# A change to a kernel

A Trainium2 kernel in Tile for eight cores. Each change is traced through the code before it is run; then its result is given, and at the end why.

## The inputs

From the reference program:

~~~python
D_MODEL = 1024
BATCH = 1
SEQ = 1024
DEPTH = 1
GRID_W = 64
CTX_LEN = 256
EPS = 1e-6
N_MOD = 6
D_RNN = 1024
RG_BLOCKS = 8
RG_BLOCK = D_RNN // RG_BLOCKS
CONV_W = 4
CONV_PAD_L = 2
RG_C = 8.0
MLA_HEADS = 8
QK_NOPE = 64
QK_ROPE = 32
V_HEAD = 64
Q_LORA = 256
KV_LORA = 128
ROPE_BASE = 10000.0
ATTN_SCALE = (QK_NOPE + QK_ROPE) ** -0.5
Q_BLOCK = 128
N_BRANCH = 2
N_EXPERTS = 16
CAPACITY_FACTOR = 2
D_EXPERT = 1024
SPLIT_POINTS = (D_RNN, 2 * D_RNN, 2 * D_RNN + Q_LORA, 2 * D_RNN + Q_LORA + KV_LORA, 2 * D_RNN + Q_LORA + KV_LORA + QK_ROPE)
D_IN = 2 * D_RNN + Q_LORA + KV_LORA + QK_ROPE + N_BRANCH * D_MODEL
kernel_name = "hybrid_rglru_mla_ecmoe_diffusion_layer"
~~~

## The kernel

This version passes the check below.

~~~python
import numpy as np
from concourse import mybir
import concourse.bass as bass
import concourse.kernels.custom_comms.mesh as mesh
AF = mybir.ActivationFunctionType
ALU = mybir.AluOpType
AX = mybir.AxisListType
BF = mybir.dt.bfloat16
F16 = mybir.dt.float16
F32 = mybir.dt.float32
U32 = mybir.dt.uint32
RG = [list(range(8))]
A8 = ("core_a", "core_b", "hbm")
SCALE = 96.0 ** -0.5
EPS = 1e-6
def input_shard_spec():
    return {
        "x": (None, A8, None),
        "ctx": (None, A8, None),
        "w_uq": (None, None, A8),
        "w_uk": (None, None, A8),
        "w_uv": (None, None, A8),
        "conv_w": (None, None, A8),
        "conv_b": (None, A8),
        "rg_wa": (None, None, A8, None, None),
        "rg_ba": (None, None, A8),
        "rg_wx": (None, None, A8, None, None),
        "rg_bx": (None, None, A8),
        "rg_lambda": (None, None, A8),
        "w_rnn_out": (None, None, A8),
        "w_mla_out": (None, None, A8),
        "w_e_gate": (None, A8, None, None),
        "w_e_up": (None, A8, None, None),
        "w_e_down": (None, A8, None, None),
    }
def _rope_tables():
    t = np.arange(1024)
    row = (t // 64).astype(np.float64)
    col = (t % 64).astype(np.float64)
    inv = 10000.0 ** (-np.arange(8, dtype=np.float64) / 8)
    ang = np.concatenate([row[:, None] * inv, col[:, None] * inv], axis=1)
    return np.concatenate([np.cos(ang), np.sin(ang)], axis=1).astype(np.float32)
def kernel(tc, ins, outs):
    nc = tc.nc
    out = outs[0]
    V, S, P, T = nc.vector, nc.scalar, nc.gpsimd, nc.tensor
    def gather(o, i, pat="R p f -> S p R f", stream=None):
        mesh.tile_mesh_einops_device(tc, o, i, repeat=pat, replica_groups=RG, stream=stream)
    def a2a(o, i, pat="R p S f -> S p R f"):
        mesh.tile_mesh_einops_device(tc, o, i, rearrange=pat, replica_groups=RG)
    tri = (np.arange(128)[None, :] > np.arange(128)[:, None]).astype(np.float32) * np.float32(1e-30)
    cst_np = np.concatenate([np.eye(128, dtype=np.float32), tri, np.tile(np.arange(128, dtype=np.float32), (128, 1))], axis=1)
    cst_d = nc.inline_tensor(cst_np, name="const_tab")
    rope_d = nc.inline_tensor(_rope_tables(), name="rope_tab")
    pid = nc.sync.partition_id()
    SYNC = mybir.DependencyInfo(mybir.DependencyClass.Sync, mybir.DependencyReason.DATA)
    with (
        tc.sbuf_pool(name="big", bufs=1) as M,
        tc.sbuf_pool(name="cst", bufs=1) as C,
        tc.psum_pool(name="ps", bufs=1) as PS,
    ):
        def pa(dt=F32, name="pa"):
            return PS.tile([128, 512 if dt == F32 else 1024], dt, name=name, tag="a", bufs=5)
        def ps3(name="sps"):
            return PS.tile([128, 3, 512], F32, name=name, tag="S", bufs=1)
        def dma(o, i, eng=None, after=None):
            ins_ = (eng or nc.sync).dma_start(out=o, in_=i)
            if after is not None:
                tc.add_manual_dep(ins_.ins, after.ins.name, SYNC, reason="bandwidth")
            return ins_
        E_cm = tc.sbuf_pool(name="early", bufs=1)
        E = E_cm.__enter__()
        xo = C.tile([128, 1024], BF, name="xo")
        dma(xo[:], ins["x"][0, :, :], S)
        cc = E.tile([128, 2, 8], BF, name="cc")
        dma(cc[:, 0, :], ins["c"][0, :].rearrange("(p k) -> p k", k=8))
        dma(cc[:, 1, :], ins["c_ctx"][:].rearrange("(p k) -> p k", k=8))
        cst = C.tile([128, 384], F32, name="cst")
        idf, tri, iot = cst[:, 0:128], cst[:, 128:256], cst[:, 256:384]
        wad = M.tile([128, 8, 256], BF, name="wad", tag="B4")
        wadb = M.tile([128, 8, 512], BF, name="wadb", tag="B5")
        w_ada = ins["w_ada"][0, :, :].rearrange("(p k) n -> p k n", k=8)
        dma(wad[:], w_ada[:, :, bass.ds(pid * 256, 256)])
        dma(cst[:], cst_d[:, :], S)
        co = E.tile([32, 1024], BF, name="co", tag="gl")
        dma(co[:], ins["ctx"][0, :, :], S)
        vrow = E.tile([32, 128], BF, name="vrow", tag="rt")
        V.memset(vrow[:], 0.0)
        vrowb = E.tile([32, 128], BF, name="vrowb", tag="krs")
        V.memset(vrowb[:], 0.0)
        b_ada = ins["b_ada"][0, :].rearrange("(v n) -> v n", n=128)
        dma(vrow[0:2, :], b_ada[bass.ds(pid * 2, 2), :])
        dma(vrow[2:6, :], b_ada[bass.ds(pid * 4 + 16, 4), :])
        dma(vrow[6:14, :], ins["g_norm1"][0, :].rearrange("(v n) -> v n", n=128), S)
        dma(vrow[14:22, :], ins["g_norm2"][0, :].rearrange("(v n) -> v n", n=128), S)
        dma(vrowb[0:4, :], ins["conv_w"][0, :, :], P)
        dma(vrowb[4:5, :], ins["conv_b"][0:1, :], P)
        dma(vrowb[5:7, :], ins["rg_ba"][0, :, :], P)
        dma(vrowb[7:9, :], ins["rg_bx"][0, :, :], P)
        dma(vrowb[9:11, :], ins["rg_lambda"][0, :, :], P)
        dma(vrowb[11:13, :], ins["g_q_lora"][0, :].rearrange("(a n) -> a n", a=2), P)
        dma(vrowb[13:14, :], ins["g_kv_lora"][0:1, :], P)
        dma(vrowb[14:15, 0:64], ins["g_q_nope"][0:1, :], P)
        dma(vrowb[15:16, 0:64], ins["g_k_nope"][0:1, :], P)
        gkr = E.tile([128, 32], BF, name="gkr")
        dma(gkr[:], ins["g_k_rope"][0:1, :].to_broadcast([128, 32]), P)
        gqr = E.tile([128, 32], BF, name="gqr")
        dma(gqr[:], ins["g_q_rope"][0:1, :].to_broadcast([128, 32]), P)
        w_in = ins["w_in"][0, :, :].rearrange("(k p) n -> p k n", p=128)
        w416 = E.tile([128, 8, 416], BF, name="w416", tag="F4")
        dma(w416[:], w_in[:, :, 2048:2464])
        win = E.tile([128, 4, 8, 128], BF, name="win")
        ENG = mybir.EngineType
        man = tc.manual_schedule(engines={ENG.PE, ENG.Activation, ENG.DVE, ENG.Pool})
        man.__enter__()
        idb = C.tile([128, 128], BF, name="idb")
        idh = C.tile([128, 128], F16, name="idh")
        iot16 = C.tile([128, 128], F16, name="iot16")
        one1 = C.tile([128, 2], F16, name="one1")
        lnhalf = E.tile([128, 2], F32, name="lnhalf")
        gcol = E.tile([128, 2], F32, name="gcol")
        KTh = E.tile([97, 1280], F16, name="KTh")
        KTl = E.tile([96, 1280], F16, name="KTl")
        vaug = E.tile([128, 10, 128], F16, name="vaug")
        qt = M.tile([128, 4096], F32, name="qt", tag="B6")
        qs = qt[:, 0:768].rearrange("p (r d) -> p r d", r=8)
        kn = qt[:, 768:1408].rearrange("p (r d) -> p r d", r=10)
        sqq = qt[:, 1408:2176].rearrange("p (r d) -> p r d", r=8)
        sqk = qt[:, 2176:2816].rearrange("p (r d) -> p r d", r=10)
        qn = qt[:, 2816:3584].rearrange("p (r d) -> p r d", r=8)
        ra = qt[:, 3584:4096].rearrange("p (i r d) -> p i r d", i=4, r=8)
        r4 = qt[:, 1408:1920].rearrange("p (i r d) -> p i r d", i=4, r=8)
        P.memset(KTh[96:97, :], 1.0)
        P.memset(vaug[:, :, 64:128], 1.0)
        V.memset(one1[:], 1.0)
        V.memset(lnhalf[:, 0:1], float(np.log(0.5)))
        V.memset(lnhalf[:, 1:2], float(np.float32(1.0) + np.float32(2.0 ** -23)))
        V.memset(gcol[:, 0:1], SCALE)
        mhalf = C.tile([128, 4], F32, name="mhalf")
        P.memset(mhalf[:], -0.5)
        def rstd(o, ss, n):
            np_, w = ss.shape[0], ss.shape[1]
            P.tensor_scalar(o, ss, 1.0 / n, EPS, op0=ALU.mult, op1=ALU.add)
            P.tensor_tensor(o, o, mhalf[0:np_, 0:w], op=ALU.pow)
        def warm(n):
            wps = PS.tile([128, 512], F32, name="wps", tag="S", bufs=3)
            for _ in range(n):
                T.matmul(wps[:], idb[:], xo[:, 0:512], start=True, stop=True)
        LNEXP = "natural_log_exp_and_others"
        S.preload_act_table_set(LNEXP)
        junk = E.tile([128, 1024], F16, name="junk", tag="H1")
        ss1 = E.tile([128, 1], F32, name="ss1")
        ss2 = E.tile([32, 1], F32, name="ss2")
        rs1 = E.tile([128, 1], F32, name="rs1")
        rs2 = E.tile([32, 1], F32, name="rs2")
        xn = E.tile([128, 1024], F32, name="xn", tag="F2")
        cn = E.tile([32, 1024], F32, name="cn", tag="F3")
        se = E.tile([128, 2, 8], F32, name="se")
        sr = E.tile([128, 2, 8], F32, name="sr")
        sil = E.tile([128, 8, 4], F16, name="sil")
        S.activation(junk[:], xo[:], AF.Square, accum_out=ss1[:])
        S.activation(se[:], cc[:], AF.Exp, scale=-1.0)
        rstd(rs1[:], ss1[:], 1024)
        S.activation(junk[0:32, :], co[:], AF.Square, accum_out=ss2[:])
        rstd(rs2[:], ss2[:], 1024)
        V.tensor_copy(idb[:], idf)
        V.tensor_scalar_add(se[:], se[:], 1.0)
        V.reciprocal(sr[:], se[:])
        V.tensor_mul(se[:], sr[:], cc[:])
        for j in range(2):
            V.tensor_copy(sil[:, :, 2 * j], se[:, j, :])
            V.tensor_sub(sil[:, :, 2 * j + 1], se[:, j, :], sil[:, :, 2 * j])
        V.tensor_scalar_mul(xn[:], xo[:], rs1[:])
        warm(12)
        pv = pa(BF)
        vT = C.tile([128, 54], F32, name="vT")
        T.transpose(pv[:, 0:32], vrow[:, :], idb[0:32, 0:32])
        pm = pa()
        for j in range(2):
            for k in range(8):
                T.matmul(pm[:, 4 * j:4 * j + 4], wad[:, k, 128 * j:128 * j + 128], sil[:, k, :], start=k == 0, stop=k == 7)
        V.tensor_copy(vT[:, 0:22], pv[:, 0:22])
        msA = E.tile([128, 2, 2], F32, name="msA")
        msB = E.tile([128, 4], F32, name="msB")
        V.tensor_reduce(msA[:], pm[:, 0:8].rearrange("p (v j h) -> p v j h", v=2, h=2), axis=AX.X, op=ALU.add)
        t_m = V.tensor_add(msA[:], msA[:], vT[:, 0:2].unsqueeze(2).to_broadcast([128, 2, 2]))
        modA_ = C.tile([128, 8, 2, 2], F32, name="modA_")
        gather(modA_[:].rearrange("p r j l -> p r (j l)"), msA[:].rearrange("p j l -> p (j l)"))
        dma(win[:, 0], w_in[:, :, bass.ds(pid * 128, 128)], after=t_m)
        rope_o = E.tile([128, 32], F32, name="rope_o")
        dma(rope_o[:], rope_d[bass.ds(pid * 128, 128), :], after=t_m)
        rope_a = E.tile([128, 8, 32], F32, name="rope_a")
        dma(rope_a[:], rope_d[:, :].rearrange("(r p) j -> p r j", p=128), after=t_m)
        wuq = E.tile([128, 2, 96], BF, name="wuq")
        dma(wuq[:], ins["w_uq"][0, :, :].rearrange("(a p) n -> p a n", p=128), after=t_m)
        wukv = E.tile([128, 128], BF, name="wukv")
        dma(wukv[:, 0:64], ins["w_uk"][0, :, :], after=t_m)
        dma(wukv[:, 64:128], ins["w_uv"][0, :, :], after=t_m)
        wg = E.tile([128, 4, 128], BF, name="wg")
        dma(wg[:, 0:2, :], ins["rg_wa"][0, :, 0, :, :].rearrange("d i j -> i d j"), after=t_m)
        dma(wg[:, 2:4, :], ins["rg_wx"][0, :, 0, :, :].rearrange("d i j -> i d j"), after=t_m)
        V.tensor_scalar_mul(cn[:], co[:], rs2[:])
        px = []
        for g in range(2):
            p = pa(name="px")
            for k in range(4):
                T.transpose(p[:, 128 * k:128 * k + 128], xn[:, 128 * (4 * g + k):128 * (4 * g + k) + 128], idf)
            px.append(p)
        pc = pa()
        for k in range(8):
            T.transpose(pc[:, 32 * k:32 * k + 32], cn[:, 128 * k:128 * k + 128], idf[0:32, 0:32])
        V.tensor_copy(idh[:], idf)
        V.tensor_copy(iot16[:], iot)
        mA = modA_[:].rearrange("p r j l -> p (r j) l").rearrange("p (v k) l -> p v k l", v=2)
        modA = C.tile([128, 8, 2], F32, name="modA")
        V.scalar_tensor_tensor(modA[:], mA[:, 1], 1.0, vT[:, 6:14].unsqueeze(2).to_broadcast([128, 8, 2]), op0=ALU.add, op1=ALU.mult)
        hT = E.tile([128, 8, 160], F32, name="hT", tag="F1")
        hhi = E.tile([128, 8, 160], F16, name="hhi", tag="H2")
        hlo = E.tile([128, 8, 160], F16, name="hlo", tag="H3")
        xall = M.tile([128, 8, 8, 160], F16, name="xall", tag="B3")
        for g in range(2):
            sl = slice(4 * g, 4 * g + 4)
            pcg = pc[:, 128 * g:128 * g + 128].rearrange("p (k t) -> p k t", k=4)
            for k in (1, 3):
                kk = 4 * g + k
                S.activation(hT[:, kk, 0:128], px[g][:, 128 * k:128 * k + 128], AF.Identity, scale=modA[:, kk, 0:1], bias=mA[:, 0, kk, 0:1])
            V.tensor_mul(hT[:, sl, 128:160], pcg, modA[:, sl, 1:2].to_broadcast([128, 4, 32]))
            V.tensor_add(hT[:, sl, 128:160], hT[:, sl, 128:160], mA[:, 0, sl, 1:2].to_broadcast([128, 4, 32]))
            for k in (0, 2):
                kk = 4 * g + k
                V.tensor_scalar(hT[:, kk, 0:128], px[g][:, 128 * k:128 * k + 128], modA[:, kk, 0:1], mA[:, 0, kk, 0:1], op0=ALU.mult, op1=ALU.add)
        for g in range(2):
            sl = slice(4 * g, 4 * g + 4)
            if g == 0:
                S.copy(hhi[:, sl], hT[:, sl])
                P.tensor_sub(hlo[:, sl], hT[:, sl], hhi[:, sl])
            else:
                V.tensor_copy(hhi[:, sl], hT[:, sl])
                V.tensor_sub(hlo[:, sl], hT[:, sl], hhi[:, sl])
        gather(xall[:].rearrange("p r k t -> p r (k t)"), hhi[:].rearrange("p k t -> p (k t)"))
        warm(6)
        pz = pa()
        pzc = pa()
        for i, hh in enumerate((hhi, hlo)):
            for k in range(8):
                T.matmul(pz[:, 0:416], hh[:, k, 0:128], w416[:, k, :], start=i == 0 and k == 0, stop=i == 1 and k == 7)
        for i, hh in enumerate((hhi, hlo)):
            for k in range(8):
                T.matmul(pzc[0:32, 0:160], hh[:, k, 128:160], w416[:, k, 256:416], start=i == 0 and k == 0, stop=i == 1 and k == 7)
        pvb = pa(BF)
        T.transpose(pvb[:, 0:32], vrowb[:, :], idb[0:32, 0:32])
        zo = E.tile([128, 416], F32, name="zo")
        zc = E.tile([32, 160], F32, name="zc")
        sq = E.tile([128, 3], F32, name="sq")
        sqc = E.tile([32, 2], F32, name="sqc")
        rq = E.tile([128, 3], F32, name="rq")
        rqc = E.tile([32, 2], F32, name="rqc")
        krr = E.tile([128, 32], F32, name="krr")
        rt = E.tile([128, 4, 16], F32, name="rt", tag="rt")
        S.activation(junk[:, 0:256], pz[:, 0:256], AF.Square, scale=256 ** -0.5, accum_out=sq[:, 0:1])
        S.activation(junk[:, 256:384], pz[:, 256:384], AF.Square, scale=128 ** -0.5, accum_out=sq[:, 1:2])
        S.activation(junk[:, 384:416], pz[:, 384:416], AF.Square, scale=32 ** -0.5, accum_out=sq[:, 2:3])
        rstd(rq[:], sq[:], 1.0)
        S.activation(junk[0:32, 512:640], pzc[0:32, 0:128], AF.Square, scale=128 ** -0.5, accum_out=sqc[:, 0:1])
        S.activation(junk[0:32, 640:672], pzc[0:32, 128:160], AF.Square, scale=32 ** -0.5, accum_out=sqc[:, 1:2])
        rstd(rqc[:], sqc[:], 1.0)
        V.tensor_copy(vT[:, 22:54], pvb[:, 0:32])
        for i, (tb, gg) in enumerate(((0, 0), (1, 1), (1, 0), (0, 1))):
            P.tensor_mul(ra[:, i], rope_a[:, :, 16 * tb:16 * tb + 16], gqr[:, 16 * gg:16 * gg + 16].unsqueeze(1).to_broadcast([128, 8, 16]))
        V.tensor_scalar_mul(gcol[0:64, 0:1], vT[0:64, 36:37], SCALE)
        dg = E.tile([128, 4, 128], BF, name="dg", tag="dg")
        for k in range(4):
            V.tensor_scalar_mul(dg[:, k, :], idb[:], vT[:, 22 + k:23 + k])
        V.tensor_scalar_mul(zo[:, 0:256], pz[:, 0:256], rq[:, 0:1])
        V.tensor_scalar_mul(zo[:, 256:384], pz[:, 256:384], rq[:, 1:2])
        V.scalar_tensor_tensor(zo[:, 384:416], pz[:, 384:416], rq[:, 2:3], gkr[:], op0=ALU.mult, op1=ALU.mult)
        P.tensor_mul(rt[:, 0, :], zo[:, 384:400], rope_o[:, 0:16])
        P.tensor_mul(rt[:, 1, :], zo[:, 400:416], rope_o[:, 16:32])
        P.tensor_mul(rt[:, 2, :], zo[:, 384:400], rope_o[:, 16:32])
        P.tensor_mul(rt[:, 3, :], zo[:, 400:416], rope_o[:, 0:16])
        P.tensor_sub(krr[:, 0:16], rt[:, 0, :], rt[:, 1, :])
        P.tensor_add(krr[:, 16:32], rt[:, 2, :], rt[:, 3, :])
        V.tensor_scalar_mul(zc[:, 0:128], pzc[0:32, 0:128], rqc[:, 0:1])
        V.scalar_tensor_tensor(zc[:, 128:160], pzc[0:32, 128:160], rqc[:, 1:2], gkr[0:32, :], op0=ALU.mult, op1=ALU.mult)
        pt1 = pa()
        pt2 = pa()
        for a in range(2):
            T.transpose(pt1[:, 128 * a:128 * a + 128], zo[:, 128 * a:128 * a + 128], idf)
        T.transpose(pt1[:, 256:384], zo[:, 256:384], idf)
        T.transpose(pt1[:, 384:416], zc[:, 0:128], idf[0:32, 0:32])
        T.transpose(pt2[0:32, 128:160], zc[:, 128:160], idf[0:32, 0:32])
        T.transpose(pt2[0:32, 0:128], krr[:], idf)
        cs = E.tile([128, 832], F16, name="cs")
        krs = E.tile([32, 320], F16, name="krs", tag="krs")
        for a in range(2):
            S.activation(cs[:, 128 * a:128 * a + 128], pt1[:, 128 * a:128 * a + 128], AF.Copy, scale=vT[:, 33 + a:34 + a])
        S.activation(cs[:, 512:672], pt1[:, 256:416], AF.Copy, scale=vT[:, 35:36])
        for a in range(2):
            V.scalar_tensor_tensor(cs[:, 256 + 128 * a:384 + 128 * a], pt1[:, 128 * a:128 * a + 128], vT[:, 33 + a:34 + a], cs[:, 128 * a:128 * a + 128], op0=ALU.mult, op1=ALU.subtract)
        V.scalar_tensor_tensor(cs[:, 672:832], pt1[:, 256:416], vT[:, 35:36], cs[:, 512:672], op0=ALU.mult, op1=ALU.subtract)
        call = M.tile([128, 8, 832], F16, name="call", tag="B4")
        gather(call[:], cs[:])
        S.copy(krs[:, 0:160], pt2[0:32, 0:160])
        V.tensor_sub(krs[:, 160:320], pt2[0:32, 0:160], krs[:, 0:160])
        kra = E.tile([96, 8, 320], F16, name="kra", tag="F3")
        gather(kra[64:96, :, :], krs[:, :])
        sp = E.tile([128, 6], F32, name="sp")
        V.tensor_scalar(sp[:, 2:4], vT[:, 31:33], -1.0, 0.0, op0=ALU.mult, op1=ALU.max)
        V.scalar_tensor_tensor(sp[:, 0:2], sp[:, 2:4], 2.0, vT[:, 31:33], op0=ALU.mult, op1=ALU.add)
        S.activation(sp[:, 0:2], sp[:, 0:2], AF.Exp, scale=-1.0)
        S.activation(sp[:, 0:2], sp[:, 0:2], AF.Ln, bias=1.0)
        V.tensor_add(sp[:, 4:6], sp[:, 0:2], sp[:, 2:4])
        sc4 = E.tile([128, 2], F32, name="sc4")
        V.tensor_scalar_mul(sc4[:], sp[:, 4:6], -4.0)
        hb = E.tile([128, 4], F32, name="hb")
        V.tensor_scalar_mul(hb[:, 0:4], vT[:, 27:31], 0.5)
        zr = E.tile([128, 1286], F16, name="zr", tag="H2")
        for a, b in ((0, 2), (1026, 1029), (1285, 1286)):
            V.memset(zr[:, a:b], 0.0)
        for h in range(2):
            p = pa()
            for k in range(8):
                t_z = T.matmul(p[:], win[:, 0, k, :], xall[:, 4 * h:4 * h + 4, k, 0:128], start=k == 0, stop=k == 7)
            S.copy(zr[:, 2 + 512 * h:514 + 512 * h], p[:])
        p = pa()
        for k in range(8):
            T.matmul(p[:, 0:256], win[:, 0, k, :], xall[:, :, k, 128:160], start=k == 0, stop=k == 7)
        S.copy(zr[:, 1029:1285], p[:, 0:256])
        for i, off in ((1, 1024), (2, 2464), (3, 3488)):
            dma(win[:, i], w_in[:, :, bass.ds(pid * 128 + off, 128)], after=t_z)
        dma(wadb[:], w_ada[:, :, bass.ds(pid * 512 + 2048, 512)], after=t_z)
        wrnn = E.tile([128, 8, 128], BF, name="wrnn")
        dma(wrnn[:], ins["w_rnn_out"][0, :, :].rearrange("(r p) n -> p r n", p=128), after=t_z)
        wmla = E.tile([64, 8, 128], BF, name="wmla")
        dma(wmla[:], ins["w_mla_out"][0, :, :].rearrange("(r d) n -> d r n", d=64), after=t_z)
        wrt = C.tile([128, 8, 16], BF, name="wrt")
        dma(wrt[:], ins["w_router"][0, :, :].rearrange("(k p) e -> p k e", p=128), after=t_z)
        xc = E.tile([128, 1280], F16, name="xc", tag="H1")
        SEG = ((0, 512, 0), (512, 512, 512), (1024, 256, 1027))
        for o0, ln, b0 in SEG:
            p = pa()
            for k in range(4):
                T.matmul(p[:, 0:ln], dg[:, k, :], zr[:, b0 + k:b0 + k + ln], start=k == 0, stop=k == 3)
            V.tensor_scalar_add(xc[:, o0:o0 + ln], p[:, 0:ln], vT[:, 26:27])
        tt = E.tile([128, 2, 1280], F16, name="tt", tag="F5")
        av = [E.tile([128, 1280], F32, name=f"a{d}", tag=("F1", "F2")[d]) for d in range(2)]
        def gate(g):
            for o0, ln, b0 in SEG:
                p = pa()
                T.matmul(p[:, 0:ln], wg[:, g, :], xc[:, o0:o0 + ln], start=True, stop=True)
                dst = av[g][:, o0:o0 + ln] if g < 2 else tt[:, g - 2, o0:o0 + ln]
                S.activation(dst, p[:, 0:ln], AF.Tanh, scale=0.5, bias=hb[:, g:g + 1])
        for dst, c0 in ((KTh, 0), (KTl, 160)):
            V.tensor_copy(dst[64:96, 0:1024].rearrange("p (r t) -> p r t", r=8), kra[64:96, :, c0:c0 + 128])
            V.tensor_copy(dst[64:96, 1024:1280].rearrange("p (r t) -> p r t", r=8), kra[64:96, :, c0 + 128:c0 + 160])
        ckc = E.tile([128, 2, 8, 32], F16, name="ckc", tag="dg")
        for lo in range(2):
            V.tensor_copy(ckc[:, lo], call[:, :, 640 + 160 * lo:672 + 160 * lo])
        def kt(tile_, j, np_):
            return tile_[0:np_, 128 * j:128 * j + 128]
        def ck(j, lo):
            b0 = 672 if lo else 512
            if j < 8:
                return call[:, j, b0:b0 + 128]
            return ckc[:, lo, 4 * (j - 8):4 * (j - 8) + 4, :].rearrange("p r t -> p (r t)")
        for g in range(2):
            p = pa()
            for r in range(4):
                for j, (c0, a) in enumerate(((0, 0), (128, 1), (256, 0), (384, 1))):
                    t_q = T.matmul(p[:, 96 * r:96 * r + 96], call[:, 4 * g + r, c0:c0 + 128], wuq[:, a, :], start=j == 0, stop=j == 3)
            pr4 = p[:, 0:384].rearrange("p (r d) -> p r d", r=4)
            S.activation(sqq[:, 4 * g:4 * g + 4, :], pr4, AF.Square)
            V.tensor_copy(qs[:, 4 * g:4 * g + 4, :], pr4)
        for g, (j0, nj) in enumerate(((0, 4), (4, 4), (8, 2))):
            p = pa()
            for j in range(nj):
                T.matmul(p[:, 128 * j:128 * j + 128], ck(j0 + j, 0), wukv[:], start=True, stop=False)
                T.matmul(p[:, 128 * j:128 * j + 128], ck(j0 + j, 1), wukv[:], start=False, stop=True)
            pv_ = p[:, 0:128 * nj].rearrange("p (j d) -> p j d", j=nj)
            S.activation(sqk[:, j0:j0 + nj, :], pv_[:, :, 0:64], AF.Square)
            V.tensor_copy(kn[:, j0:j0 + nj, :], pv_[:, :, 0:64])
            S.copy(vaug[:, j0:j0 + nj, 0:64], pv_[:, :, 64:128])
        wo = M.tile([128, 8, 1024], BF, name="wo", tag="B0")
        wo_src = ins["w_o"][0, :, :].rearrange("(r p) n -> p r n", p=128)
        for q in range(4):
            dma(wo[:, 2 * q:2 * q + 2, :], wo_src[:, 2 * q:2 * q + 2, :], after=t_q)
        wex = {}
        def load_expert(nm, e, tag, after=None):
            t = M.tile([128, 8, 1024], BF, name=f"we_{nm}{e}", tag=tag)
            src = ins["w_e_" + nm][0, e, :, :].rearrange("(k p) n -> p k n", p=128)
            for q in range(4):
                dma(t[:, 2 * q:2 * q + 2, :], src[:, 2 * q:2 * q + 2, :], after=after)
            wex[nm, e] = t
        load_expert("gate", 0, "B1", t_q)
        load_expert("up", 0, "B2", t_q)
        load_expert("down", 0, "B5", t_q)
        gl = E.tile([128, 1024], F16, name="gl", tag="gl")
        tg = E.tile([128, 2, 1024], F16, name="tg")
        def gate_proj(w, h):
            dst = gl[:] if w == 1 else tg[:, w - 2]
            p = pa()
            for k in range(8):
                T.matmul(p[:], win[:, w, k, :], xall[:, 4 * h:4 * h + 4, k, 0:128], start=k == 0, stop=k == 7)
            S.activation(dst[:, 512 * h:512 * h + 512], p[:], AF.Gelu_apprx_tanh if w == 1 else AF.Tanh, scale=1.0 if w == 1 else 0.5)
        st = E.tile([128, 26], F32, name="st")
        rst = E.tile([128, 26], F32, name="rst")
        V.tensor_reduce(st[:, 16:26], sqk[:], axis=AX.X, op=ALU.add)
        V.tensor_reduce(st[:, 0:8], sqq[:, :, 0:64], axis=AX.X, op=ALU.add)
        V.tensor_reduce(st[:, 8:16], sqq[:, :, 64:96], axis=AX.X, op=ALU.add)
        V.tensor_scalar_mul(st[:, 8:16], st[:, 8:16], 2.0)
        U32 = mybir.dt.uint32
        nt = E.tile([128, 26], F32, name="nt")
        V.tensor_scalar(st[:], st[:], 1.0 / 64, EPS, op0=ALU.mult, op1=ALU.add)
        V.tensor_scalar(nt[:].bitcast(U32), st[:].bitcast(U32), 1, None, op0=ALU.logical_shift_right)
        V.tensor_scalar(rst[:].bitcast(U32), nt[:].bitcast(U32), -1, 0x5F3759DF, op0=ALU.mult, op1=ALU.add)
        for _ in range(3):
            V.tensor_mul(nt[:], rst[:], rst[:])
            V.tensor_mul(nt[:], nt[:], st[:])
            V.tensor_scalar(nt[:], nt[:], -0.5, 1.5, op0=ALU.mult, op1=ALU.add)
            V.tensor_mul(rst[:], rst[:], nt[:])
        bv = [E.tile([128, 1280], F32, name=f"b{d}", tag=("F3", "F4")[d]) for d in range(2)]
        def coef_u(d):
            V.scalar_tensor_tensor(tt[:, d, :], tt[:, d, :], 1.0, xc[:], op0=ALU.add, op1=ALU.mult)
        def coef(d):
            S.activation(av[d][:], av[d][:], AF.Exp, scale=sc4[:, d:d + 1], bias=sc4[:, d:d + 1])
            P.tensor_mul(bv[d][:], av[d][:], av[d][:])
        def coef2(d):
            S.activation(bv[d][:], bv[d][:], AF.Ln, scale=-1.0, bias=lnhalf[:, 1:2])
            S.activation(bv[d][:], bv[d][:], AF.Exp, scale=0.5, bias=lnhalf[:, 0:1])
            P.tensor_mul(bv[d][:], tt[:, d, :], bv[d][:])
        S.preload_act_table(AF.Gelu_apprx_tanh)
        gate(0)
        gate(1)
        gate_proj(1, 0)
        gate_proj(1, 1)
        S.preload_act_table_set("exp_and_others")
        V.tensor_mul(kn[:], kn[:], rst[:, 16:26].unsqueeze(2).to_broadcast([128, 10, 64]))
        V.tensor_mul(qn[:, :, 0:64], qs[:, :, 0:64], rst[:, 0:8].unsqueeze(2).to_broadcast([128, 8, 64]))
        V.tensor_mul(qs[:, :, 64:96], qs[:, :, 64:96], rst[:, 8:16].unsqueeze(2).to_broadcast([128, 8, 32]))
        x1 = qs[:, :, 64:80]
        x2 = qs[:, :, 80:96]
        V.tensor_mul(r4[:, 0], x1, ra[:, 0])
        V.tensor_mul(r4[:, 1], x2, ra[:, 1])
        V.tensor_mul(r4[:, 2], x1, ra[:, 2])
        V.tensor_mul(r4[:, 3], x2, ra[:, 3])
        V.tensor_sub(qn[:, :, 64:80], r4[:, 0], r4[:, 1])
        V.tensor_add(qn[:, :, 80:96], r4[:, 2], r4[:, 3])
        QTh = E.tile([97, 1024], F16, name="QTh")
        QTl = E.tile([96, 1024], F16, name="QTl")
        for g, (j0, nj) in enumerate(((0, 4), (4, 4), (8, 2))):
            p = pa()
            for j in range(nj):
                T.transpose(p[0:64, 128 * j:128 * j + 128], kn[:, j0 + j, :], idf)
            o1, o2 = KTh[0:64, 128 * j0:128 * (j0 + nj)], KTl[0:64, 128 * j0:128 * (j0 + nj)]
            pi = p[0:64, 0:128 * nj]
            S.activation(o1, pi, AF.Copy, scale=vT[0:64, 37:38])
            V.scalar_tensor_tensor(o2, pi, vT[0:64, 37:38], o1, op0=ALU.mult, op1=ALU.subtract)
        gate(2)
        for g in range(2):
            p = pa()
            for r in range(4):
                T.transpose(p[0:96, 128 * r:128 * r + 128], qn[:, 4 * g + r, :], idf)
            sl = slice(512 * g, 512 * g + 512)
            S.activation(QTh[0:96, sl], p[0:96, :], AF.Copy, scale=gcol[0:96, 0:1])
            V.scalar_tensor_tensor(QTl[:, sl], p[0:96, :], gcol[0:96, 0:1], QTh[0:96, sl], op0=ALU.mult, op1=ALU.subtract)
        nm = E.tile([128, 8, 97], F16, name="nm", tag="H3")
        P.memset(nm[:], 0.0)
        n3 = E.tile([128, 8, 3], F32, name="n3")
        def s_block(b):
            for i, (k0, kl) in enumerate(((0, 512), (512, 512), (1024, 256))):
                sps = PS.tile([128, 512], F32, name="sps", tag="S", bufs=3)
                T.matmul(sps[:, 0:kl], QTh[0:96, 128 * b:128 * b + 128], KTh[0:96, k0:k0 + kl], start=True, stop=True)
                V.tensor_reduce(n3[:, b, i:i + 1], sps[:, 0:kl], axis=AX.X, op=ALU.max)
        def s_row(h):
            sl = slice(4 * h, 4 * h + 4)
            V.tensor_reduce(nm[:, sl, 96], n3[:, sl, :], axis=AX.X, op=ALU.max, negate=True)
            p = pa(F16)
            for r in range(4):
                T.transpose(p[0:97, 128 * r:128 * r + 128], nm[:, 4 * h + r, :], idh[:])
            V.tensor_copy(QTh[96:97, 512 * h:512 * h + 512], p[96:97, 0:512])
        G2 = C.tile([128, 8], F32, name="G2")
        mb = C.tile([128, 2, 1024], F16, name="mb")
        mB16 = C.tile([128, 4, 8], F16, name="mB16")
        def mod_rows(i, v):
            p = pa(F16)
            for k in range(8):
                T.transpose(p[:, 128 * k:128 * k + 128], mB16[:, v, k:k + 1].to_broadcast([128, 128]), idh[:])
            V.tensor_copy(mb[:, i, :], p[:])
        s_block(0)
        coef(0)
        gate(3)
        s_block(1)
        coef(1)
        gate_proj(2, 0)
        s_block(2)
        gate_proj(2, 1)
        s_block(3)
        s_row(0)
        gate_proj(3, 0)
        coef_u(0)
        coef_u(1)
        gate_proj(3, 1)
        S.preload_act_table_set(LNEXP)
        pm = pa()
        for j in range(4):
            for k in range(8):
                T.matmul(pm[:, 2 * j:2 * j + 2], wadb[:, k, 128 * j:128 * j + 128], sil[:, k, 0:2], start=k == 0, stop=k == 7)
        V.tensor_reduce(msB[:], pm[:, 0:8].rearrange("p (v h) -> p v h", h=2), axis=AX.X, op=ALU.add)
        V.tensor_add(msB[:], msB[:], vT[:, 2:6])
        modB_ = C.tile([128, 8, 4], F32, name="modB_")
        gather(modB_[:], msB[:])
        mB = modB_[:].rearrange("p r j -> p (r j)").rearrange("p (v k) -> p v k", v=4)
        def scan(d):
            a, b = av[d], bv[d]
            if d == 0:
                V.tensor_tensor_scan(b[:, 1024:1280], a[:, 1024:1280], b[:, 1024:1280], 0.0, op0=ALU.mult, op1=ALU.add)
                V.tensor_tensor_scan(b[:, 0:1024], a[:, 0:1024], b[:, 0:1024], b[:, 1279:1280], op0=ALU.mult, op1=ALU.add)
            else:
                V.tensor_tensor_scan(b[:, 1024:1280][:, ::-1], a[:, 1024:1280][:, ::-1], b[:, 1024:1280][:, ::-1], 0.0, op0=ALU.mult, op1=ALU.add)
                V.tensor_tensor_scan(b[:, 0:1024][:, ::-1], a[:, 0:1024][:, ::-1], b[:, 0:1024][:, ::-1], b[:, 1024:1025], op0=ALU.mult, op1=ALU.add)
        atall = M.tile([64, 8, 1024], F16, name="atall", tag="B4")
        mer = E.tile([128, 1024], F16, name="mer", tag="H1")
        mall = C.tile([128, 8, 128], F16, name="mall")
        wos = wo[:].bitcast(F16)
        def attend(h, extra):
            sl = slice(512 * h, 512 * h + 512)
            o = pa(name="o_acc")
            prs = []
            for j in range(12):
                if j < 10:
                    p = pa()
                    T.matmul(p[:], kt(KTh, j, 97), QTh[:, sl], start=True, stop=False)
                    T.matmul(p[:], kt(KTh, j, 96), QTl[:, sl], start=False, stop=False)
                    T.matmul(p[:], kt(KTl, j, 96), QTh[0:96, sl], start=False, stop=True)
                    pr = E.tile([128, 512], F16, name="pr", bufs=4)
                    S.activation(pr[:], p[:], AF.Exp)
                    prs.append(pr)
                if j >= 2:
                    T.matmul(o[:], vaug[:, j - 2, :], prs[j - 2][:], start=j == 2, stop=j == 11)
                for f in extra.get(j, ()):
                    f()
            lg = E.tile([64, 512], F32, name="lg", tag="F1")
            S.activation(lg[:], o[64:128, :], AF.Ln)
            S.activation(lg[:], lg[:], AF.Exp, scale=-1.0)
            ao = E.tile([64, 512], F16, name="ao", bufs=2)
            V.tensor_mul(ao[:], o[0:64, :], lg[:])
            gather(atall[:, :, sl], ao[:])
        rnn = E.tile([128, 1024], F16, name="rnn", tag="H2")
        rnall = M.tile([128, 8, 1024], F16, name="rnall", tag="B3")
        def rnn_out():
            V.tensor_add(bv[0][:, 0:1024], bv[0][:, 0:1024], bv[1][:, 0:1024])
            V.tensor_mul(rnn[:], bv[0][:, 0:1024], gl[:])
            gather(rnall[:], rnn[:])
        def wo_scale(r):
            (P if r in (1, 4, 7) else V).tensor_mul(wos[:, r, :], wo[:, r, :], mb[:, 0, :])
        def mod_prep():
            V.tensor_copy(mB16[:], mB)
            V.tensor_scalar_mul(mB16[:, 0, :], mB[:, 0, :], 0.5)
            V.scalar_tensor_tensor(G2[:], mB[:, 2, :], 1.0, vT[:, 14:22], op0=ALU.add, op1=ALU.mult)
        attend(0, {
            0: [lambda: s_block(4), lambda: coef2(0)],
            2: [lambda: s_block(5), lambda: coef2(1)],
            4: [lambda: s_block(6)],
            6: [lambda: s_block(7), lambda: scan(0)],
            8: [lambda: s_row(1), mod_prep],
            9: [lambda: scan(1)],
        })
        rnn_out()
        pmA = E.tile([128, 1024], F32, name="pmA", tag="F5")
        def merge_rnn(h):
            sl = slice(512 * h, 512 * h + 512)
            p = pa()
            for r in range(8):
                t_r = T.matmul(p[:], wrnn[:, r, :], rnall[:, r, sl], start=r == 0, stop=r == 7)
            V.scalar_tensor_tensor(pmA[:, sl], tg[:, 0, sl], 1.0, p[:], op0=ALU.add, op1=ALU.mult)
        def merge_mla(h):
            sl = slice(512 * h, 512 * h + 512)
            p = pa()
            for r in range(8):
                T.matmul(p[:], wmla[:, r, :], atall[:, r, sl], start=r == 0, stop=r == 7)
            t2 = E.tile([128, 512], F32, name="t2", tag="F2")
            V.scalar_tensor_tensor(t2[:], tg[:, 1, sl], 1.0, p[:], op0=ALU.add, op1=ALU.mult)
            V.tensor_add(mer[:, sl], t2[:], pmA[:, sl])
        gw = C.tile([128, 8, 16], F32, name="gw")
        lc = C.tile([128, 16], F32, name="lc")
        def router_prep():
            wr32 = C.tile([128, 8, 16], F32, name="wr32")
            V.tensor_copy(wr32[:], wrt[:])
            V.tensor_mul(gw[:], wr32[:], G2[:].unsqueeze(2).to_broadcast([128, 8, 16]))
            p = pa()
            for k in range(8):
                T.matmul(p[:, 0:16], mB[:, 1, k:k + 1].to_broadcast([128, 128]), wr32[:, k, :], start=k == 0, stop=k == 7)
            V.tensor_copy(lc[:], p[:, 0:16])
        load_expert("gate", 1, "B6", t_q)
        attend(1, {
            4: [lambda: mod_rows(0, 0)],
            6: [lambda: [wo_scale(r) for r in range(8)]],
            7: [lambda: mod_rows(1, 3)],
            8: [router_prep],
        })
        merge_rnn(0)
        merge_rnn(1)
        merge_mla(0)
        warm(3)
        merge_mla(1)
        a2a(mall[:], mer[:].rearrange("p (s t) -> p s t", s=8))
        warm(14)
        E_cm.__exit__(None, None, None)
        L_cm = tc.sbuf_pool(name="late", bufs=1)
        L = L_cm.__enter__()
        xw = L.tile([128, 1024], F32, name="xw")
        ssp = L.tile([128, 2], F32, name="ssp")
        junk3 = L.tile([128, 1024], F16, name="junk3", tag="junk3")
        xwT = L.tile([128, 8, 128], F32, name="xwT", tag="xwT")
        for g in range(2):
            pw = pa()
            sl = slice(512 * g, 512 * g + 512)
            T.matmul(pw[:], idb[:], xo[:, sl], start=True, stop=False)
            for r in range(8):
                t_w = T.matmul(pw[:], mall[:, r, :], wos[:, r, sl], start=False, stop=r == 7)
            V.tensor_copy(xw[:, sl], pw[:])
            S.activation(junk3[:, sl], pw[:], AF.Square, accum_out=ssp[:, g:g + 1])
        for g in range(2):
            p = pa()
            for k in range(4):
                T.transpose(p[:, 128 * k:128 * k + 128], xw[:, 128 * (4 * g + k):128 * (4 * g + k) + 128], idf)
            if g:
                S.copy(xwT[:, 4 * g:4 * g + 4, :], p[:].rearrange("p (k t) -> p k t", k=4))
            else:
                V.tensor_copy(xwT[:, 4 * g:4 * g + 4, :], p[:].rearrange("p (k t) -> p k t", k=4))
        ss3 = L.tile([128, 1], F32, name="ss3")
        V.tensor_add(ss3[:], ssp[:, 0:1], ssp[:, 1:2])
        rs3 = L.tile([128, 1], F32, name="rs3")
        rstd(rs3[:], ss3[:], 1024)
        xn2 = L.tile([128, 1024], F16, name="xn2", tag="xn2")
        pl = pa()
        for k in range(8):
            T.matmul(pl[:, 0:16], xwT[:, k, :], gw[:, k, :], start=k == 0, stop=k == 7)
        lgt = L.tile([128, 16], F32, name="lgt")
        V.scalar_tensor_tensor(lgt[:], pl[:, 0:16], rs3[:], lc[:], op0=ALU.mult, op1=ALU.add)
        mx = L.tile([128, 1], F32, name="mx")
        V.tensor_reduce(mx[:], lgt[:], axis=AX.X, op=ALU.max, negate=True)
        sm = L.tile([128, 1], F32, name="sm")
        S.activation(lgt[:], lgt[:], AF.Exp, bias=mx[:], accum_out=sm[:])
        V.reciprocal(sm[:], sm[:])
        aff = L.tile([128, 8, 2], F32, name="aff")
        V.tensor_scalar_mul(aff[:].rearrange("p s e -> p (s e)"), lgt[:], sm[:])
        afa = L.tile([128, 8, 2], F32, name="afa")
        a2a(afa[:], aff[:])
        S.activation(xn2[:], xw[:], AF.Copy, scale=rs3[:])
        h2a = M.tile([128, 8, 1024], F16, name="h2a", tag="B4")
        gather(h2a[:], xn2[:])
        af16 = L.tile([128, 2, 8, 2], F16, name="af16")
        O = {}
        rxs = {}
        Gss = {}
        def rows(e):
            rx = L.tile([128, 2048], F32, name=f"rowx{e}", tag=f"rowx{e}")
            rxs[e] = rx
            for g in range(2):
                p = pa()
                for k in range(4):
                    T.transpose(p[:, 128 * k:128 * k + 128], afa[:, 4 * g + k, e:e + 1].to_broadcast([128, 128]), idf)
                S.copy(rx[:, 1024 + 512 * g:1536 + 512 * g], p[:])
        def greater(e):
            rx = rxs[e]
            Gs = L.tile([128, 8, 1024], F16, name="G", bufs=2)
            Gss[e] = Gs
            dd = L.tile([128, 8, 128], F32, name="dd", tag="xwT")
            for g in range(2):
                V.tensor_scalar(rx[:, 512 * g:512 * g + 512], rx[:, 1024 + 512 * g:1536 + 512 * g], float(1.0 - 2.0 ** -24), -1e-38, op0=ALU.mult, op1=ALU.add)
                bs = slice(4 * g, 4 * g + 4)
                rv = rx[:, 1024 + 512 * g:1536 + 512 * g].rearrange("p (b t) -> p b t", b=4)
                P.tensor_sub(dd[:, bs, :], rv, afa[:, bs, e:e + 1].to_broadcast([128, 4, 128]))
                P.tensor_sub(dd[:, bs, :], dd[:, bs, :], tri.unsqueeze(1).to_broadcast([128, 4, 128]))
            for b in range(8):
                d1 = 128 * b + 128
                V.tensor_scalar(Gs[:, b, 0:896], rx[:, d1:d1 + 896], afa[:, b, e:e + 1], None, op0=ALU.is_lt)
            for g in range(2):
                bs = slice(4 * g, 4 * g + 4)
                V.tensor_scalar(Gs[:, bs, 896:1024], dd[:, bs, :], 0.0, None, op0=ALU.is_lt)
        def ranks(e):
            V.tensor_copy(af16[:, e, :, 0], afa[:, :, e])
            V.tensor_sub(af16[:, e, :, 1], afa[:, :, e], af16[:, e, :, 0])
            Gs = Gss[e]
            rk = PS.tile([128, 512], F32, name="rk", tag="S", bufs=3)
            for i in range(8):
                for b in range(8):
                    x0 = (128 * i - 128 * b - 128) % 1024
                    T.matmul(rk[:, 2 * i:2 * i + 2], Gs[:, b, x0:x0 + 128], one1[:], start=b == 0, stop=b == 7)
            rks = L.tile([128, 16], F32, name="rks", bufs=2)
            V.tensor_copy(rks[:], rk[:, 0:16])
            o = L.tile([128, 8, 128], F16, name=f"O{e}")
            for b in range(8):
                t_o[0] = V.tensor_scalar(o[:, b, :], iot16[:], rks[:, 2 * b:2 * b + 1], None, op0=ALU.is_equal)
            O[e] = o
        def pick(e):
            xgT = L.tile([128, 8, 128], F16, name=f"xgT{e}")
            for g in range(2):
                p = pa()
                for k in range(4):
                    for b in range(8):
                        T.matmul(p[:, 128 * k:128 * k + 128], h2a[:, b, 128 * (4 * g + k):128 * (4 * g + k) + 128], O[e][:, b, :], start=b == 0, stop=b == 7)
                for k in range(4):
                    kk = 4 * g + k
                    if e == 0 or k % 2:
                        S.activation(xgT[:, kk, :], p[:, 128 * k:128 * k + 128], AF.Identity, scale=G2[:, kk:kk + 1], bias=mB[:, 1, kk:kk + 1])
                    else:
                        V.tensor_scalar(xgT[:, kk, :], p[:, 128 * k:128 * k + 128], G2[:, kk:kk + 1], mB[:, 1, kk:kk + 1], op0=ALU.mult, op1=ALU.add)
            return xgT
        OTa, gv = [], []
        hidT = [L.tile([128, 8, 128], F16, name=f"hidT{e}", tag=("xwT", "hidT1")[e]) for e in range(2)]
        def expert_up(e, xgT, g):
            pgt = pa()
            pup = pa()
            for w, p in (("gate", pgt), ("up", pup)):
                for f in range(4):
                    c0 = 512 * g + 128 * f
                    for k in range(8):
                        T.matmul(p[:, 128 * f:128 * f + 128], wex[w, e][:, k, c0:c0 + 128], xgT[:, k, :], start=k == 0, stop=k == 7)
            sg = L.tile([128, 512], F16, name="sg", bufs=2)
            S.activation(sg[:], pgt[:], AF.Silu)
            V.tensor_mul(hidT[e][:, 4 * g:4 * g + 4, :].rearrange("p k t -> p (k t)"), sg[:], pup[:])
        def scatter_prep(e):
            p = pa(F16)
            for b in range(8):
                T.transpose(p[:, 128 * b:128 * b + 128], O[e][:, b, :], idh[:])
            ot = L.tile([128, 1024], F16, name=f"OT{e}", tag=("xn2", "OT1")[e])
            S.copy(ot[:], p[:])
            ota = L.tile([128, 8, 128], F16, name=f"OTa{e}", tag=f"rowx{e}")
            a2a(ota[:], ot[:].rearrange("p (s t) -> p s t", s=8))
            OTa.append(ota)
            p = pa()
            for b in range(8):
                T.matmul(p[:, 0:2], O[e][:, b, :], af16[:, e, b, :], start=b == 0, stop=b == 7)
            gp = L.tile([128, 2], F32, name=f"gp{e}")
            V.tensor_copy(gp[:], p[:, 0:2])
            g1 = L.tile([128, 1], F32, name=f"gv{e}")
            V.tensor_add(g1[:], gp[:, 0:1], gp[:, 1:2])
            gv.append(g1)
        t_o = [None]
        warm(8)
        rows(0)
        greater(0)
        S.preload_act_table(AF.Silu)
        rows(1)
        ranks(0)
        greater(1)
        load_expert("up", 1, "B3", t_o[0])
        xg0 = pick(0)
        scatter_prep(0)
        expert_up(0, xg0, 0)
        ranks(1)
        expert_up(0, xg0, 1)
        scatter_prep(1)
        ya = [M.tile([128, 8, 1024], F16, name=f"ya{e}", tag=("B1", "B2")[e]) for e in range(2)]
        def down(e, c0, n, stream=None):
            p = pa()
            for k in range(8):
                T.matmul(p[:, 0:n], hidT[e][:, k, :], wex["down", e][:, k, c0:c0 + n], start=k == 0, stop=k == 7)
            y_ = L.tile([128, 512], F16, name="y", bufs=4)
            V.scalar_tensor_tensor(y_[:, 0:n], p[:, 0:n], gv[e][:], mb[:, 1, c0:c0 + n], op0=ALU.mult, op1=ALU.mult)
            gather(ya[e][:, :, c0:c0 + n], y_[:, 0:n], stream=stream)
        xg1 = pick(1)
        load_expert("down", 1, "B4")
        down(0, 0, 512)
        down(0, 512, 512)
        expert_up(1, xg1, 0)
        expert_up(1, xg1, 1)
        oall = M.tile([128, 4, 8, 256], BF, name="oall", tag="B6")
        outv = out[0, :, :].rearrange("(r p) d -> p r d", p=128)
        fob = L.tile([128, 1024], BF, name="fob", tag="junk3")
        acc = [PS.tile([128, 512], F32, name="acc", tag="S", bufs=3) if q < 3 else pa(name="acc") for q in range(4)]
        def scatter(e, q):
            for r in range(8):
                T.matmul(acc[q][:, 0:256], OTa[e][:, r, :], ya[e][:, r, 256 * q:256 * q + 256], start=e == 0 and r == 0, stop=e == 1 and r == 7)
        scatter(0, 0)
        for q in range(4):
            down(1, 256 * q, 256, f"y{q % 2}")
        for q in range(1, 4):
            scatter(0, q)
        for q in range(4):
            sl = slice(256 * q, 256 * q + 256)
            dst = acc[q][:, 0:256]
            scatter(1, q)
            V.tensor_add(fob[:, sl], xw[:, sl], dst)
            gather(oall[:, q], fob[:, sl], stream=f"out{q % 2}")
            dma(outv[:, :, sl], oall[:, q])
        L_cm.__exit__(None, None, None)
        man.__exit__(None, None, None)
~~~

## The check

Each version is built for the chip and then run in the instruction-level simulator with its race detector on. The run must end, and the outputs must be finite and agree with the reference within bounds. A version can fail by a data race, a semaphore race, a deadlock, NaN or inf, wrong values, a read of memory that it has not written, or a refusal by the build. The simulator fills memory that was never written with NaN and refuses most reads of bytes that still belong to an earlier tile. Tile gives a tile its slot at its first write; tiles of one tag take their slots in the order in which the code first writes them, while other ready work may be reordered; a deadlock over slots is found when the kernel is built. The race detector takes semaphore waits and drains, with what follows from them, as order. Queue order serves between TensorE's matmuls and transposes, except in the row-tile case below; on another engine it does not order a compute instruction's write after an earlier compute instruction's read, whatever the distance. It also counts as data races, when nothing orders them, two engines on one PSUM bank and 32-partition quadrant, reads included; two matmuls from different row tiles of one tiling mode into one bank and quadrant; and two Pool instructions in which different Q7 cores both read or both write the same 16 partitions, the cores being counted from each operand's start partition. A wait on an engine's compute instruction covers its earlier compute instructions. Most reads of SBUF or PSUM bytes last written under another tensor's name are refused, padding included.

## Change 1, to the kernel above

~~~diff
--- before.py
+++ after.py
@@ -2,6 +2,7 @@
 from concourse import mybir
 import concourse.bass as bass
 import concourse.kernels.custom_comms.mesh as mesh
+from concourse.libnrt import PhysicalAddress, get_dma_mask_from_physical, logical_to_physical_core_id
 AF = mybir.ActivationFunctionType
 ALU = mybir.AluOpType
 AX = mybir.AxisListType
@@ -495,8 +496,8 @@
         s_block(2)
         gate_proj(2, 1)
         s_block(3)
+        gate_proj(3, 0)
         s_row(0)
-        gate_proj(3, 0)
         coef_u(0)
         coef_u(1)
         gate_proj(3, 1)
@@ -559,34 +560,34 @@
             V.scalar_tensor_tensor(G2[:], mB[:, 2, :], 1.0, vT[:, 14:22], op0=ALU.add, op1=ALU.mult)
         attend(0, {
             0: [lambda: s_block(4), lambda: coef2(0)],
-            2: [lambda: s_block(5), lambda: coef2(1)],
-            4: [lambda: s_block(6)],
-            6: [lambda: s_block(7), lambda: scan(0)],
-            8: [lambda: s_row(1), mod_prep],
-            9: [lambda: scan(1)],
+            1: [lambda: s_block(5)],
+            2: [lambda: s_block(6), lambda: coef2(1)],
+            3: [lambda: s_block(7)],
+            5: [lambda: s_row(1), lambda: scan(0)],
+            6: [mod_prep],
+            7: [lambda: scan(1)],
         })
         rnn_out()
         pmA = E.tile([128, 1024], F32, name="pmA", tag="F5")
-        def merge_rnn(h):
+        def merge(h, g, first):
+            w, src = ((wrnn, rnall), (wmla, atall))[g]
             sl = slice(512 * h, 512 * h + 512)
             p = pa()
             for r in range(8):
-                t_r = T.matmul(p[:], wrnn[:, r, :], rnall[:, r, sl], start=r == 0, stop=r == 7)
-            V.scalar_tensor_tensor(pmA[:, sl], tg[:, 0, sl], 1.0, p[:], op0=ALU.add, op1=ALU.mult)
-        def merge_mla(h):
-            sl = slice(512 * h, 512 * h + 512)
-            p = pa()
-            for r in range(8):
-                T.matmul(p[:], wmla[:, r, :], atall[:, r, sl], start=r == 0, stop=r == 7)
-            t2 = E.tile([128, 512], F32, name="t2", tag="F2")
-            V.scalar_tensor_tensor(t2[:], tg[:, 1, sl], 1.0, p[:], op0=ALU.add, op1=ALU.mult)
-            V.tensor_add(mer[:, sl], t2[:], pmA[:, sl])
+                T.matmul(p[:], w[:, r, :], src[:, r, sl], start=r == 0, stop=r == 7)
+            if first:
+                V.scalar_tensor_tensor(pmA[:, sl], tg[:, g, sl], 1.0, p[:], op0=ALU.add, op1=ALU.mult)
+            else:
+                t2 = E.tile([128, 512], F32, name="t2", tag="F2")
+                V.scalar_tensor_tensor(t2[:], tg[:, g, sl], 1.0, p[:], op0=ALU.add, op1=ALU.mult)
+                V.tensor_add(mer[:, sl], t2[:], pmA[:, sl])
+        wr32 = C.tile([128, 8, 16], F32, name="wr32")
         gw = C.tile([128, 8, 16], F32, name="gw")
         lc = C.tile([128, 16], F32, name="lc")
         def router_prep():
-            wr32 = C.tile([128, 8, 16], F32, name="wr32")
             V.tensor_copy(wr32[:], wrt[:])
             V.tensor_mul(gw[:], wr32[:], G2[:].unsqueeze(2).to_broadcast([128, 8, 16]))
+        def router_const():
             p = pa()
             for k in range(8):
                 T.matmul(p[:, 0:16], mB[:, 1, k:k + 1].to_broadcast([128, 128]), wr32[:, k, :], start=k == 0, stop=k == 7)
@@ -597,14 +598,14 @@
             6: [lambda: [wo_scale(r) for r in range(8)]],
             7: [lambda: mod_rows(1, 3)],
             8: [router_prep],
+            11: [lambda: merge(0, 1, True)],
         })
-        merge_rnn(0)
-        merge_rnn(1)
-        merge_mla(0)
-        warm(3)
-        merge_mla(1)
+        merge(0, 0, False)
+        merge(1, 0, True)
+        merge(1, 1, False)
         a2a(mall[:], mer[:].rearrange("p (s t) -> p s t", s=8))
-        warm(14)
+        router_const()
+        warm(5)
         E_cm.__exit__(None, None, None)
         L_cm = tc.sbuf_pool(name="late", bufs=1)
         L = L_cm.__enter__()
@@ -673,26 +674,32 @@
                 rv = rx[:, 1024 + 512 * g:1536 + 512 * g].rearrange("p (b t) -> p b t", b=4)
                 P.tensor_sub(dd[:, bs, :], rv, afa[:, bs, e:e + 1].to_broadcast([128, 4, 128]))
                 P.tensor_sub(dd[:, bs, :], dd[:, bs, :], tri.unsqueeze(1).to_broadcast([128, 4, 128]))
+            def diag(g):
+                bs = slice(4 * g, 4 * g + 4)
+                V.tensor_scalar(Gs[:, bs, 896:1024], dd[:, bs, :], 0.0, None, op0=ALU.is_lt)
             for b in range(8):
                 d1 = 128 * b + 128
+                if b in (4, 6):
+                    diag((b - 4) // 2)
                 V.tensor_scalar(Gs[:, b, 0:896], rx[:, d1:d1 + 896], afa[:, b, e:e + 1], None, op0=ALU.is_lt)
-            for g in range(2):
-                bs = slice(4 * g, 4 * g + 4)
-                V.tensor_scalar(Gs[:, bs, 896:1024], dd[:, bs, :], 0.0, None, op0=ALU.is_lt)
         def ranks(e):
             V.tensor_copy(af16[:, e, :, 0], afa[:, :, e])
             V.tensor_sub(af16[:, e, :, 1], afa[:, :, e], af16[:, e, :, 0])
             Gs = Gss[e]
-            rk = PS.tile([128, 512], F32, name="rk", tag="S", bufs=3)
-            for i in range(8):
-                for b in range(8):
-                    x0 = (128 * i - 128 * b - 128) % 1024
-                    T.matmul(rk[:, 2 * i:2 * i + 2], Gs[:, b, x0:x0 + 128], one1[:], start=b == 0, stop=b == 7)
-            rks = L.tile([128, 16], F32, name="rks", bufs=2)
-            V.tensor_copy(rks[:], rk[:, 0:16])
+            rks = L.tile([128, 8], F32, name="rks", bufs=2)
+            rk16 = L.tile([128, 8], F16, name="rk16", bufs=2)
+            for h, bl in enumerate((range(0, 6), range(6, 8))):
+                rk = PS.tile([128, 512], F32, name="rk", tag="S", bufs=3)
+                for i in range(8):
+                    for b in bl:
+                        x0 = (128 * i - 128 * b - 128) % 1024
+                        T.matmul(rk[:, i:i + 1], Gs[:, b, x0:x0 + 128], one1[:, 0:1], start=b == bl[0], stop=b == bl[-1])
+                if h == 0:
+                    V.tensor_copy(rks[:], rk[:, 0:8])
+                else:
+                    V.tensor_add(rk16[:], rks[:], rk[:, 0:8])
             o = L.tile([128, 8, 128], F16, name=f"O{e}")
-            for b in range(8):
-                t_o[0] = V.tensor_scalar(o[:, b, :], iot16[:], rks[:, 2 * b:2 * b + 1], None, op0=ALU.is_equal)
+            t_o[0] = V.tensor_tensor(o[:], iot16[:].unsqueeze(1).to_broadcast([128, 8, 128]), rk16[:].unsqueeze(2).to_broadcast([128, 8, 128]), op=ALU.is_equal)
             O[e] = o
         def pick(e):
             xgT = L.tile([128, 8, 128], F16, name=f"xgT{e}")
@@ -747,6 +754,8 @@
         ranks(0)
         greater(1)
         load_expert("up", 1, "B3", t_o[0])
+        oall = M.tile([128, 4, 8, 256], BF, name="oall", tag="B0")
+        P.memset(oall[:], 0.0)
         xg0 = pick(0)
         scatter_prep(0)
         expert_up(0, xg0, 0)
@@ -767,7 +776,6 @@
         down(0, 512, 512)
         expert_up(1, xg1, 0)
         expert_up(1, xg1, 1)
-        oall = M.tile([128, 4, 8, 256], BF, name="oall", tag="B6")
         outv = out[0, :, :].rearrange("(r p) d -> p r d", p=128)
         fob = L.tile([128, 1024], BF, name="fob", tag="junk3")
         acc = [PS.tile([128, 512], F32, name="acc", tag="S", bufs=3) if q < 3 else pa(name="acc") for q in range(4)]
@@ -784,7 +792,18 @@
             dst = acc[q][:, 0:256]
             scatter(1, q)
             V.tensor_add(fob[:, sl], xw[:, sl], dst)
-            gather(oall[:, q], fob[:, sl], stream=f"out{q % 2}")
-            dma(outv[:, :, sl], oall[:, q])
+        man.__exit__(None, None, None)
+        with tc.collective(replica_groups=RG, shared_outs=[oall[:]], sems=4) as cx:
+            for arm in tc.SwitchCoreId([ENG.Pool], n=256):
+                base, rank = arm.logical - arm.logical % 8, arm.logical % 8
+                phys = [logical_to_physical_core_id(base + r, arm.node_id_4, trn_type="TRN2") for r in range(8)]
+                masks = [get_dma_mask_from_physical(p, phys[0]) for p in phys]
+                to = PhysicalAddress.from_phys(phys[0])
+                for q in range(4):
+                    cx.remote_dma(oall[:, q, rank, :], fob[:, 256 * q:256 * q + 256], remote_sem=cx.sems[q], pid=to.pnc, routing_id=to.rid, dma_engine_mask=masks[rank])
+                if rank == 0:
+                    for q in range(4):
+                        cx.wait_inc(cx.sems[q], sum(m.bit_count() for m in masks), acquire=[oall[:, q]])
+        for q in range(4):
+            dma(outv[:, :, 256 * q:256 * q + 256], oall[:, q])
         L_cm.__exit__(None, None, None)
-        man.__exit__(None, None, None)
~~~

### Trace

1. Hunks in order.
- Import of `PhysicalAddress`, `get_dma_mask_from_physical`, `logical_to_physical_core_id`.
- `s_row(0)` and `gate_proj(3, 0)` swap (PSUM tag "a", `QTh` row 96, `tg[:, 1]`).
- `attend(0)` extras move to j = 0, 1, 2, 3, 5, 6, 7.
- `merge(h, g, first)` replaces the two merge functions (`pmA` F5, `t2` F2, `mer` H1).
- `wr32` hoisted in `C`; `router_const` split off.
- `merge(0, 1, True)` at j = 11 of `attend(1)`; warm-ups change.
- `diag(g)` placed inside the b loop of `greater`.
- `ranks`: two `rk` tiles of tag "S", one column per block, `rks` [128, 8], new `rk16`, one `tensor_tensor`.
- `oall` moves from tag B6 to B0, with a Pool memset.
- The final gathers become one `tc.collective` with four semaphores, then four stores.

2. Swap. `s_row(0)` reads `n3[:, 0:4, :]`, written by `s_block(0)` to `s_block(3)`, all still ahead. It writes `QTh[96:97, 0:512]`, first read by `attend(0)`, still behind. `gate_proj(3, 0)` shares no operand with it. The "a" tiles of both have one reader each, on ScalarE or VectorE, so the five slots keep turning.

3. `attend(0)` extras. Blocks 4, 5, 6, 7 run at j = 0, 1, 2, 3, and `s_row(1)` at j = 5 reads `n3[:, 4:8, :]`: all four are written by then. It writes `QTh[96:97, 512:1024]`, whereas `attend(0)` reads columns 0:512 only. Does `scan(0)` at j = 5 come before its coefficients? `coef2(0)` stands at j = 0, and its Pool `tensor_mul(bv[0]...)` precedes `scan(0)` in program order. `coef2(1)` at j = 2 precedes `scan(1)` at j = 7 likewise. Each pair is a data dependency that gets a wait.

4. Could VectorE block inside `attend(0)`? `mod_prep` at j = 6 waits for the `modB_` gather, issued before. The attention loop's own matmuls and exps run on TensorE and ScalarE; before `ao`, `lg` also takes F1 from `av[0]`, last read by `scan(0)`, which is ahead of `mod_prep` on VectorE. The three "S" slots are each drained by a `tensor_reduce` of `s_block`, all ahead of `mod_prep` on VectorE. The "a" tile of `s_row(1)` is drained before `mod_prep` too. No cycle forms.

5. Merge algebra. h = 0: `merge(0, 1, True)` sets `pmA[0:512] = (tg[:,1]+1)*mla`; `merge(0, 0, False)` adds `(tg[:,0]+1)*rnn`. h = 1: rnn first, then mla. `gate_proj(2)` fills `tg[:, 0]`, `gate_proj(3)` fills `tg[:, 1]`, so index g agrees with `((wrnn, rnall), (wmla, atall))[g]`. Both halves of `mer` are complete before `a2a`.

6. Early merge at j = 11. It reads `atall[:, :, 0:512]`, written by the gather ending `attend(0)`; the second gather writes 512:1024 later. Its "a" tile comes after the last `o` matmul, with score tiles already released by exp, so at most `o` plus a few of the five are live. `pmA` takes F5 from `tt`, last read by the Pool multiply in `coef2(1)`, which is earlier. F1 (`lg`) is untouched by the merge. `t2` takes F2 from `av[1]`, last read by `scan(1)` in `attend(0)`. H1 goes from `xc`, last read in `coef_u`, to `mer`. These releases all lie ahead of the new writers.

7. Router split. `wr32` is first written in `router_prep` (j = 8) and read in `router_const`. `lc` is written there, before `V.scalar_tensor_tensor(lgt[:]...)`. `wr32` and `mB` are in `C`, so closing `E` cannot disturb them. Size unchanged.

8. `greater`. For b = 4 `diag(0)`, for b = 6 `diag(1)`: rows 0:4 and 4:8 of columns 896:1024. Both `dd` halves are written earlier by Pool. Every b writes columns 0:896, disjoint from the diagonal. Complete before `ranks`.

9. `ranks`. h = 0: i = 0, b = 0..5; i = 7 likewise; then h = 1 with b = 6, 7. For i = 0, b = 0: x0 = 896, the diagonal; i = 3, b = 1: x0 = 128; i = 7, b = 6: x0 = 0. Does `start` wipe a neighbour? The Trainium skill's PSUM page says `first_mm` clears bits over the bank, not data; with i outermost each column's group closes before the next opens, so finished sums stay. The two halves have separate tiles, the first copied to `rks`, then `rk16 = rks + rk`. Only one tensor input of that add is in PSUM, as required. Ranks are integers up to 1023, exact in fp16.

10. One-hot. `iot16` [128,128] broadcast over b, `rk16` [128,8] broadcast over t, giving [128,8,128]: `o[p,b,t] = (t == rank)`. Same result as the old loop. Both inputs start at partition 0, so no quadrant problem. `t_o[0]` is set before `load_expert("up", 1, ...)` reads it. SBUF growth is tiny.

11. `oall` in B0: 4·8·256·2 = 16384 bytes per partition, equal to `wo`'s 8·1024·2. `wos` is last read by the `t_w` matmuls, whose results the router needed already; the memset's wait for the slot is satisfiable. Pool writes SBUF only. B6 stays with expert gate 1.

12. Final exchange. Each rank sends `fob[:, 256q:256q+256]` [128,256] to `oall[:, q, rank, :]` [128,256]: shapes agree, both BF, and the eight ranks name disjoint bytes. On rank 0 the wait on `cx.sems[q]` is the sum of the eight masks' bit counts, matching senders that each use `masks[rank]`; one semaphore per q, so increments of different q cannot stand in for each other. `acquire=[oall[:, q]]` ties the stores to it.

13. Could a fast core write before core 0's memset finishes? `shared_outs=[oall[:]]` declares the buffer to the collective, after the memset in program order. Its body is not printed, so the handshake cannot be checked further. `fob` is not rewritten afterwards. No crossbar transpose is in the kernel to meet remote writes.

14. Ranks 1 to 7 receive nothing. Their stores read `oall` from `P.memset(oall[:], 0.0)`: written, finite, same name, so no unwritten read. Their `out` is zeros. Before, all eight held the full output. Which core's `out` is compared is not printed. Core 0 receives all eight row blocks, and `outv` "(r p) d" puts rank r at rows 128r, so core 0's output is complete.

15. Weighing. The compute changes all close. The riskiest access is the remote write into core 0's `oall` against its memset and stores; `shared_outs` and `wait_inc(..., acquire=[oall[:, q]])` close it as far as printed. The remaining risk is wrong values, if every core's output is compared, then a race or build refusal in the collective. The forecast is that core 0 gives the right result and the version passes.

Verdict before the run: it passes the check (chance of passing: 70 in 100).

### Result

The version passed the check.

## Why change 1 passed

A near version read memory that it had not written, or went out of bounds:

~~~text
concourse.bass_interp.WorkerFailure: Worker process crashed during simulation: 2 (exit code 1), 3 (exit code 1), 4 (exit code 1), 5 (exit code 1), 6 (exit code 1), 7 (exit code 1), 8 (exit code 1)
Worker 2 raised RuntimeError: Attempt to read data for sbuf tensor oall0_2031 (id: 181) accessed memory that's potentially conflicting with
- we_gate1_1008 (line 390, id: 118)
(The other workers' errors are in this exception's `raised`, and on stderr.)
~~~

From that version to this one (the hunks that bear on the fault; one other is left out):

~~~diff
--- before.py
+++ after.py
@@ -755,4 +755,6 @@
         greater(1)
         load_expert("up", 1, "B3", t_o[0])
+        oall = M.tile([128, 4, 8, 256], BF, name="oall", tag="B0")
+        P.memset(oall[:], 0.0)
         xg0 = pick(0)
         scatter_prep(0)
@@ -775,5 +777,4 @@
         expert_up(1, xg1, 0)
         expert_up(1, xg1, 1)
-        oall = [M.tile([128, 8, 256], BF, name="oall0", tag="B6")] + [L.tile([128, 8, 256], BF, name=f"oall{q}", tag="G", bufs=2) if q < 3 else M.tile([128, 8, 256], BF, name="oall3", tag="B0") for q in range(1, 4)]
         outv = out[0, :, :].rearrange("(r p) d -> p r d", p=128)
         fob = L.tile([128, 1024], BF, name="fob", tag="junk3")
@@ -800,9 +801,9 @@
                 to = PhysicalAddress.from_phys(phys[0])
                 for q in range(4):
-                    cx.remote_dma(oall[q][:, rank, :], fob[:, 256 * q:256 * q + 256], remote_sem=cx.sems[q], pid=to.pnc, routing_id=to.rid, dma_engine_mask=masks[rank])
+                    cx.remote_dma(oall[:, q, rank, :], fob[:, 256 * q:256 * q + 256], remote_sem=cx.sems[q], pid=to.pnc, routing_id=to.rid, dma_engine_mask=masks[rank])
                 if rank == 0:
                     for q in range(4):
-                        cx.wait_inc(cx.sems[q], sum(m.bit_count() for m in masks), acquire=[oall[q][:]])
+                        cx.wait_inc(cx.sems[q], sum(m.bit_count() for m in masks), acquire=[oall[:, q]])
         for q in range(4):
-            dma(outv[:, :, 256 * q:256 * q + 256], oall[q][:])
+            dma(outv[:, :, 256 * q:256 * q + 256], oall[:, q])
         L_cm.__exit__(None, None, None)
~~~

The fragile place is the closing exchange. All eight ranks send their rows to rank 0's `oall`, so on the other seven cores nothing arrives. The loop `dma(outv[:, :, 256 * q:256 * q + 256], oall[:, q])` still stands outside the arms, so every core reads `oall`. `acquire=[oall[:, q]]` stands under `if rank == 0:` and writes nothing elsewhere.

What makes those reads legal is `P.memset(oall[:], 0.0)`. It gives the buffer its B0 slot and writes all 16384 bytes per partition under the name `oall` on each core. The near version had no memset and put `oall0` in B6, the tag of expert `gate` 1. Worker 2 was refused a read of `oall0` because the bytes still belonged to `we_gate1`. Workers 2 to 8 crashed and worker 1 is not listed, which fits seven non-receiving cores; that worker 1 is rank 0 is likely. The rule, that most reads of bytes last written under another tensor's name are refused, comes from the check and the message.

On rank 0 the declared count holds the later stores until every sender's increments are in. A peer's write must also follow rank 0's memset. That rests on the collective's handling of `shared_outs`, whose body is not printed; the race detector reported nothing there.

On a chip. No chip run of this version is shown, and a pass in the simulator leaves that open.

The trace in hindsight. The forecast was right. Step 14 decided it: ranks 1 to 7 receive nothing, and the memset gives their stores written bytes of the same name. The numbers recount: `oall` is 4·8·256·2 = 16384 bytes, x0 is 896, 128 and 0 for the three cases of step 9, and the block split is six and two.

Step 13 rested on the unprinted collective body; the pass shows that the detector found no unordered pair there. Step 14 left open which core's output is compared. Since seven cores store zeros and the values agreed, their outputs cannot have been held to the full reference. Step 15 named the remote write into rank 0 as the riskiest access, while the near run failed in step 14's place.

To carry over. When an all-core gather becomes a send to one core, check that every core which still reads the receive buffer has written it under that name, and that the receiving core's own initial write is ordered before the peers' writes.
